# A change to a kernel

A Trainium2 kernel in Tile. Each change is traced through the code before it is run; then its result is given, and at the end why.

## The inputs

From the reference program:

~~~python
D_MODEL = 1024
BATCH = 1
SEQ = 1024
DEPTH = 1
MIX_WIDTH = D_MODEL
DA_WIDTH = MIX_WIDTH // 2
ML_WIDTH = MIX_WIDTH - DA_WIDTH
DA_HEADS = 4
DA_VDIM = DA_WIDTH // DA_HEADS
DA_QKDIM = DA_VDIM // 2
DA_QK_COLS = DA_HEADS * 2 * DA_QKDIM
ML_HEADS = 4
ML_DIM = ML_WIDTH // ML_HEADS
ML_CHUNK = 64
ML_CONV = 4
FFN_CONV = 3
D_FF = 2816
Q_BLOCK = 128
NORM_EPS = 1e-6
IN_SIZES = (DA_QK_COLS, DA_QK_COLS, DA_WIDTH, 2 * ML_WIDTH, ML_WIDTH, ML_WIDTH, ML_HEADS, ML_HEADS)
IN_COLS = DA_QK_COLS * 2 + DA_WIDTH + 4 * ML_WIDTH + 2 * ML_HEADS
kernel_name = "hybrid_diffattn_mlstm_convglu"
_first_inputs = setup_inputs
_narrow_inputs = setup_inputs
~~~

The reference program's inputs, by name, type and shape:

~~~text
x: float32 [1, 1024, 1024]
attn_norm_w: float32 [1, 1024]
w_in: float32 [1, 1024, 3592]
mlstm_conv_w: float32 [1, 4, 1024]
mlstm_conv_b: float32 [1, 1024]
mlstm_igate_b: float32 [1, 4]
mlstm_fgate_b: float32 [1, 4]
lambda_q1: float32 [1, 64]
lambda_k1: float32 [1, 64]
lambda_q2: float32 [1, 64]
lambda_k2: float32 [1, 64]
diff_norm_w: float32 [1, 128]
mlstm_norm_w: float32 [1, 512]
w_out: float32 [1, 1024, 1024]
ffn_norm_w: float32 [1, 1024]
w_up: float32 [1, 1024, 5632]
ffn_conv_w: float32 [1, 3, 5632]
ffn_conv_b: float32 [1, 5632]
w_down: float32 [1, 2816, 1024]
final_norm_w: float32 [1024]
~~~

## The kernel

This version passes the check below. Parts that the changes do not touch are left out, as marked.

~~~python
import math
from contextlib import ExitStack
import numpy as np
import concourse.bass as bass
import concourse.tile as tile
from concourse import bass_utils, mybir
from concourse._compat import with_exitstack
F32 = mybir.dt.float32
F32R = mybir.dt.float32r
I32 = mybir.dt.int32
AF = mybir.ActivationFunctionType
ALU = mybir.AluOpType
PSUM = bass.MemoryType.PSUM
P = 128
S = 1024
D = 1024
NT = S // P
KC = D // P
H = 4
DFF = 2816
NJ = DFF // P
EPS = 1e-6
LAM_INIT = 0.8 - 0.6 * math.exp(-0.3 * 0)
CK = 128 ** -0.5
BIG = 1.0e34
SLOPE = [2.0 ** (-8.0 * (h + 1) / H) for h in range(H)]
LEAD = 5
DLEAD = 4
LAST = ([0, 1, 2], [3])
HELD = 4
YB = 3
RSC = -2.0 ** -13
@with_exitstack
def tile_hybrid(ctx: ExitStack, tc: tile.TileContext, I: dict, out: bass.AP):
    nc = tc.nc
    V = nc.vector
    A = nc.scalar
    PE = nc.tensor
    GP = nc.gpsimd
    cp = ctx.enter_context(tc.tile_pool(name="cp", bufs=1))
    sp = ctx.enter_context(tc.tile_pool(name="sp", bufs=2))
    dp = ctx.enter_context(tc.tile_pool(name="dp", bufs=1, space=bass.MemoryType.DRAM))
    class Scope:
        def __init__(self, name, **kw):
            self.st = ExitStack()
            self.pool = self.st.enter_context(tc.tile_pool(name=name, bufs=1, reuse_waits="tile", **kw))
        def t(self, shape, dt=F32, tag=None, bufs=1):
            return self.pool.tile(shape, dt, name=tag, tag=tag, bufs=bufs)
        def close(self):
            self.st.close()
    wp = Scope("wp")
    def sm8(n=8, name="s8"):
        return sp.tile([P, n], F32, name=name, tag=name)
    def rsqrt(v, n, k=""):
        y = sm8(n, "rs_a" + k)
        V.tensor_scalar(y.bitcast(I32), v.bitcast(I32), -0.5, 1597463007.0, op0=ALU.mult, op1=ALU.add)
        for i in range(3):
            u = sm8(n, "rs_u" + k)
            V.tensor_tensor(u, y, y, op=ALU.mult)
            V.scalar_tensor_tensor(u, u, -0.5, v, op0=ALU.mult, op1=ALU.mult)
            y2 = sm8(n, f"rs_{i}" + k)
            V.scalar_tensor_tensor(y2, u, 1.5, y, op0=ALU.add, op1=ALU.mult)
            y = y2
        return y
    def meps(ss, n, width, k=""):
        v = sm8(n, "mv" + k)
        V.tensor_scalar(v, ss, 1.0 / width, EPS, op0=ALU.mult, op1=ALU.add)
        return v
    cst = cp.tile([P, 4, P], F32, name="cst")
    ident, tri, mask, sel = (cst[:, i, :] for i in range(4))
    par = cp.tile([P, 56], F32, name="par")
# ... lines 72 to 74 left out
    gb = cp.tile([P, 8], F32, name="gb")
    lm = cp.tile([64, 4], F32, name="lm")
    ones = cp.tile([P, P], F32, name="ones")
    GP.memset(ones, 1.0)
    fcw = cp.tile([P, 2 * NJ, 4], F32, name="fcw")
    first = cp.tile([P, 1], F32, name="first")
    A.activation(first, ones[:, 0:1], AF.Tanh)
    V.tensor_scalar(wos[:, 0:4], wos[:, 0:4], 1.0 - LAM_INIT, None, op0=ALU.mult)
    mixed = dp.tile([NT, P, D], F32, name="mixed")
    x2d = dp.tile([NT, P, D], F32, name="x2d")
    actd = dp.tile([NJ, P, S], F32, name="actd")
    def split(dst, src, loeng, scale=None):
        if scale is None:
            A.activation(dst[:, 0, :], src, AF.Copy)
            loeng.tensor_tensor(dst[:, 1, :], src, dst[:, 0, :].bitcast(F32), op=ALU.subtract)
        else:
            A.activation(dst[:, 0, :], src, AF.Copy, scale=scale)
            V.scalar_tensor_tensor(dst[:, 1, :], src, scale, dst[:, 0, :].bitcast(F32), op0=ALU.mult, op1=ALU.subtract)
    def wtile():
        return wp.t([P, 2, 512], F32R, "w", 8)
    HV = (slice(0, 512), slice(512, 1024))
    def wpiece(src, scale, loeng, alloc=wtile):
        f = wp.t([P, 1024], F32, "wf", 2)
        nc.sync.dma_start(f, src)
        hl = []
        for t in HV:
            dst = alloc()
            hl.append(dst)
            split(dst, f[:, t], loeng, scale)
        return hl
# ... lines 105 to 111 left out
    def getw(ahead):
        n = used[0]
        used[0] += 1
        while len(made) < min(n + 1 + ahead, len(specs)):
            made.append(wpiece(*specs[len(made)]))
        return made[n]
    def ahead(n):
        while len(made) < min(used[0] + n, len(specs)):
            made.append(wpiece(*specs[len(made)]))
    def mm3(ps, sh, sl, mh, ml, first, last):
        PE.matmul(ps, sh, mh, start=first, stop=False)
        PE.matmul(ps, sh, ml, start=False, stop=False)
        PE.matmul(ps, sl, mh, start=False, stop=last)
    def mm3b(ps, sh, sl, w, first, last):
        PE.matmul(ps, sh, w[:, 0, :], start=first, stop=False)
        PE.matmul(ps, sl, w[:, 0, :], start=False, stop=False)
        PE.matmul(ps, sh, w[:, 1, :], start=False, stop=last)
    px = Scope("px")
    pr0 = Scope("pr0", side="right")
    pq = Scope("pq", side="right")
    pa = Scope("pa", side="right")
    psA = Scope("psA", space=PSUM)
    flip = [0]
    def small(shape):
        flip[0] ^= 1
        return psA.t(shape, tag="sa" if flip[0] else "sb")
    def big(shape):
        return psA.t(shape, tag="big", bufs=2)
    def mmps():
        return psA.t([P, 512], tag="mm", bufs=2)
    def rotate(n):
        return (mmps, lambda: big([P, 512]), lambda: small([P, 512]))[n % 3]()
    def banks(n):
        if n % 2 == 0:
            b = [big([P, S]) for _ in range(2)]
            return [b[k // 2][:, HV[k % 2]] for k in range(4)]
        return [mmps(), mmps(), small([P, 512]), small([P, 512])]
    XS = [P, 2, 512]
    WHERE = {"B11": (0, 0), "B12": (0, 1), "B21": (1, 0), "B22": (1, 1)}
    xb, raw = {}, {}
    def xbt():
        return px.t(XS, F32R, "xb", 16)
    def load_raw(n, i, tile_, cuts=False):
        a, hf = WHERE[n]
        k = 4 * a + 2 * i
        for c in ([slice(0, 1), slice(1, 2)] if cuts else [slice(0, 2)]):
            nc.sync.dma_start(tile_[:, c, :], I["xT"][:, k + c.start:k + c.stop, HV[hf]])
            if cuts and c.start == 0:
                first_weights()
    def split_x(n, i, f):
        hi, lo = xbt(), xbt()
        for c in range(2):
            k = 4 * WHERE[n][0] + 2 * i + c
            A.activation(hi[:, c, :], f[:, c, :], AF.Copy, scale=anw[:, k:k + 1])
            V.scalar_tensor_tensor(lo[:, c, :], f[:, c, :], anw[:, k:k + 1], hi[:, c, :].bitcast(F32), op0=ALU.mult, op1=ALU.subtract)
        xb.setdefault(n, []).append((hi, lo))
    def block(n, kc):
        return tuple(t[:, kc % 2, :] for t in xb[n][kc // 2])
    def xpart(kc, hf):
        return block(("B11", "B21", "B12", "B22")[kc // 4 + 2 * hf], kc % 4)
    ssx = cp.tile([P, NT], F32, name="ssx")
    wgf = pa.t([P, 512], tag="s", bufs=1)
    wg = wgf[:, 0:KC * 8].rearrange("p (c g) -> p c g", g=8)
    def square(tt):
        f = pa.t([P, S], tag="gs") if tt in (1, 3) else pr0.t([P, S], tag="B0")
        nc.sync.dma_start(f, I["x"][tt])
        A.activation(f, f, AF.Square, accum_out=ssx[:, tt:tt + 1])
    def scale_raw(n):
        for i in range(2):
            for c in range(2):
                k = 4 * WHERE[n][0] + 2 * i + c
                x_ = raw[n][i][:, c, :]
                V.tensor_scalar(x_, x_, anw[:, k:k + 1], None, op0=ALU.mult)
    wl, wt_, wn = [], {}, [0]
    WAHEAD = 6
    def wload(*srcs, spare=False):
        f = pa.t([P, 1024], tag="ta", bufs=4) if spare else wp.t([P, 1024], F32, "wf", 2)
        for s_, t in zip(srcs, HV if len(srcs) == 2 else (slice(0, 1024),)):
            nc.sync.dma_start(f[:, t], s_)
        return f
    def wprep(n):
        while wn[0] < min(n, len(wl)):
            wl[wn[0]](wn[0])
            wn[0] += 1
    def wtake(k, ahead=WAHEAD):
        wprep(k + 1 + ahead)
        return wt_.pop(k)
    def put(k, src, loeng):
        wt_[k] = wtile()
        split(wt_[k], src, loeng)
    shared = {}
    def half_pair(k, j, hf):
        if k == 0:
            nc.sync.dma_start(shared["f"][:, HV[1]], I["w_st"][2][:, HV[0]])
        elif k == 8:
            shared["f"] = shared["f8"]
        elif j % 2 == 0:
            shared["f"] = wload(*(I["w_st"][2 * jj][:, HV[hf]] for jj in (j, j + 1)))
        f = shared["f"][:, HV[j % 2]]
        if k < 2:
            wt_[k] = wtile()
# ... lines 213 to 216 left out
    def first_weights():
        f = shared["f"] = wp.t([P, 1024], F32, "wf", 2)
        nc.sync.dma_start(f[:, HV[0]], I["w_st"][0][:, HV[0]])
    def o_piece(k, i):
        if i % 2 == 0:
            shared["f"] = wload(I["w_mv"][2, i // 2])
        put(k, shared["f"][:, HV[i % 2]], V)
    for hf in range(2):
        wl += [lambda k, j=j, hf=hf: half_pair(k, j, hf) for j in range(4)]
        wl += [lambda k, i=i: o_piece(k, i) for i in range(4 * hf, 4 * hf + 4)]
    PORD = {0: (7, 4, 5, 6, 3)}
    GT, UP = {}, {}
    def pair_piece(k, j, p):
        h0, h1 = HV
# ... lines 231 to 247 left out
    OORD = (7, 4, 5, 6, 3)
    held = {}
    def hold(i):
        d = held[i] = pr0.t([P, 1024], tag="B0") if i else pa.t([P, 1024], tag="ta", bufs=4)
        nc.sync.dma_start(d, I["w_mv"][0, i])
        return d
# ... lines 254 to 274 left out
    def sum_raw(d, x_, y):
        for i in range(2):
            (V if i else GP).tensor_tensor(raw[d][i], raw[x_][i], raw[y][i], op=ALU.subtract)
    def split_sum(n, src, alloc=xbt, loeng=V):
        for f in raw[src]:
            hi, lo = alloc(), alloc()
            A.activation(hi, f, AF.Copy)
            loeng.tensor_tensor(lo, f, hi.bitcast(F32), op=ALU.subtract)
            xb.setdefault(n, []).append((hi, lo))
    RAWT = {"B11": (pq, "mqk", 8), "B12": (pq, "mqk", 8), "B21": (pa, "ta", 4), "B22": (pa, "ta", 4)}
    def get_raw(n, i):
        sc, tag, b = RAWT[n]
        f = sc.t(XS, tag=tag, bufs=b)
        raw.setdefault(n, []).append(f)
        load_raw(n, i, f, (n, i) == ("B11", 0))
        return f
    for i in range(2):
        f = get_raw("B11", i)
        if i == 0:
            wprep(1)
        split_x("B11", i, f)
        wprep(2 + 2 * i)
    scale_raw("B11")
    nc.sync.dma_start(cst, I["cst"])
    nc.sync.dma_start(wg, I["wg"])
    wprep(6)
    for n in ("B21", "B12", "B22"):
        if n == "B22":
            shared["f8"] = wload(*(I["w_st"][2 * jj][:, HV[1]] for jj in (0, 1)))
        for i in range(2):
            f = get_raw(n, i)
        scale_raw(n)
        if n != "B12":
            split_sum(n, n)
        if n == "B12":
            sum_raw("B11", "B12", "B11")
        wprep(8)
    sum_raw("B12", "B22", "B12")
    sum_raw("B22", "B22", "B11")
    sum_raw("B21", "B21", "B22")
    square(0)
    UP[0] = px.t(XS, tag="xb", bufs=16).rearrange("p c t -> p (c t)")
    nc.sync.dma_start(UP[0], I["w_st"][1])
    for tt in range(1, NT):
        square(tt)
    nc.sync.dma_start(gb, I["gb"].partition_broadcast(P))
    nc.sync.dma_start(lm, I["lm"])
    nc.sync.dma_start(fcw, I["fcw"])
    wg16 = pa.t([P, KC, 16], F32R, "wg16")
    V.tensor_copy(wg16[:, :, 0:8], wg)
    V.tensor_tensor(wg16[:, :, 8:16], wg, wg16[:, :, 0:8].bitcast(F32), op=ALU.subtract)
    rstd = cp.tile([P, NT], F32, name="rstd")
    rstdc = cp.tile([P, NT], F32, name="rstdc")
    rstdh = cp.tile([P, NT], F32, name="rstdh")
    RB = pr0.t([P, S], tag="RB")
    def stats():
        r = rsqrt(meps(ssx, NT, D), NT)
        V.tensor_copy(rstd, r)
        V.tensor_scalar(rstdc, r, CK, None, op0=ALU.mult)
        V.tensor_scalar(rstdh, r, 0.5, None, op0=ALU.mult)
        for hf in range(2):
            rbp = small([P, 512])
            for i in range(4):
                tt = hf * 4 + i
                PE.transpose(rbp[:, i * P:(i + 1) * P], rstd[:, tt:tt + 1].broadcast_to([P, P]), ident)
            A.activation(RB[:, hf * 512:(hf + 1) * 512], rbp, AF.Copy)
    def st_mm(ps, w, kc, hf):
        wt = w[kc // 4]
        k = slice(kc % 4 * P, (kc % 4 + 1) * P)
        mm3(ps, wt[:, 0, k], wt[:, 1, k], *xpart(kc, hf), kc == 0, kc == KC - 1)
    PROD = {1: "B11", 2: "B21", 3: "B22", 4: "T4", 5: "T1", 6: "T2", 7: "T3"}
    G = [pq.t([P, S], tag="mqk", bufs=8) for _ in range(4)]
    U = {}
    Tt = [pq.t([P, 2, 512], tag="Tt", bufs=4) for _ in range(4)]
    gs = pa.t([16, S], tag="gs")
    nprod = [0]
    def add(dst, src, ps):
        V.tensor_tensor(dst, src, ps, op=ALU.add)
    def qk_mm(ps, w, p, kc):
        k = slice(kc * P, (kc + 1) * P)
        mm3(ps, w[:, 0, k], w[:, 1, k], *block(PROD[p], kc), kc == 0, kc == 3)
    def tok(tiles, tt):
        return tiles[tt // 2][:, tt % 2, :]
    def od_mm(p, k, n):
        pss = banks(n)
        for kc in range(4):
            w = wtake(k + kc)
            sh, sl = block(PROD[p], kc)
            for tt in range(4):
                t = slice(tt * P, (tt + 1) * P)
                mm3b(pss[tt], sh[:, t], sl[:, t], w, kc == 0, kc == 3)
        return pss
    def gates_mm(*blocks):
        gp = small([16, 512])
        for n, (b, c0) in enumerate(blocks):
            for kc in range(4):
                for m, x_ in enumerate(block(b, kc)):
                    PE.matmul(gp, wg16[:, c0 + kc, :], x_, start=(n, kc, m) == (0, 0, 0), stop=(n, kc, m) == (len(blocks) - 1, 3, 1))
        return gp
    k = 0
    for p in (1, 2):
        for j in (0, 2):
            pss = [rotate(p + j // 2 + 1 if p == 1 else 4 - j // 2) for _ in range(2)]
            ws = [wtake(k + i, 4 if k == 0 else WAHEAD) for i in range(2)]
            for kc in range(4):
                for ps, w in zip(pss, ws):
                    qk_mm(ps, w, p, kc)
            for i in range(2):
                g0, g1 = (G[j + i][:, t] for t in HV)
                if p == 1:
                    A.activation(g1, pss[i], AF.Copy)
                else:
                    add(g0, g1, pss[i])
            k += 2
        pss = od_mm(p, k, p)
        k += 4
        for tt in range(4):
            if p == 1:
                A.activation(tok(Tt, 4 + tt), pss[tt], AF.Copy)
            else:
                add(tok(Tt, tt), tok(Tt, 4 + tt), pss[tt])
        if p == 1:
            split_sum("T4", "B21", loeng=GP)
            split_sum("T3", "B12", lambda: pr0.t(XS, F32R, "vda", 4))
        gp = gates_mm(("B11", 0) if p == 1 else ("B21", 4))
        if p == 1:
            V.tensor_copy(gs[:, HV[0]], gp)
            V.tensor_copy(gs[:, HV[1]], gp)
            split_sum("T1", "B11")
        else:
            add(gs[:, HV[0]], gs[:, HV[0]], gp)
            split_sum("T2", "B22")
    def conv_qk(ct, u):
        V.tensor_tensor(u, u, RB, op=ALU.mult)
        acc = pa.t([P, S], tag="ta", bufs=4)
        A.activation(acc, u, AF.Identity, bias=mcb[:, ct:ct + 1], scale=mcw[:, ct, 3:4])
        for d in (1, 2, 3):
            V.scalar_tensor_tensor(acc[:, d:], u[:, :S - d], mcw[:, ct, 3 - d:4 - d], acc[:, d:], op0=ALU.mult, op1=ALU.add)
        A.activation(u, acc, AF.Silu)
    def sums(p, first, g1, u0, u1, ps):
        if first == 7:
            todo = {4: [(u0, u1)], 5: [(u1, u1), (g1, g1)], 6: [(u0, u0), (u1, u1), (g1, g1)], 3: [(g1, g1)]}
        else:
            todo = {6: [(g1, g1)], 7: [(u0, g1)], 5: [(u1, u0), (g1, g1)], 4: [(u0, u0)], 3: [(g1, g1)]}
        if (first, p) == (7, 7):
            add(u1, g1, ps)
            return
        for dst, src in todo[p]:
            add(dst, src, ps)
    for j in range(4):
        order = PORD.get(j, (6, 7, 5, 4, 3))
        U[j] = pq.t([P, S], tag="mqk", bufs=8)
        for n, p in enumerate(order):
            ps = rotate(5 * j + n)
            w = wtake(k)
            k += 1
            for kc in range(4):
                qk_mm(ps, w, p, kc)
            sums(p, order[0], G[j][:, HV[1]], *(U[j][:, t] for t in HV), ps)
            if (j, p) == (0, 6):
                stats()
        if j == 0:
            gp = gates_mm(("T1", 0), ("B22", 4))
            add(gs[:, HV[1]], gs[:, HV[1]], gp)
        conv_qk(2 * j, G[j])
        conv_qk(2 * j + 1, U[j])
        if j == 0:
            for tt in range(4):
                A.activation(tok(Tt, tt), tok(Tt, tt), AF.Tanh, scale=rstdh[:, tt:tt + 1])
    mq, mk = [[(G if ct % 2 == 0 else U)[ct // 2] for ct in r] for r in (range(4), range(4, 8))]
    def reload(n, tags):
        for i, tag in enumerate(tags):
            f = (pr0 if tag == "B0" else pa).t(XS, tag=tag)
            load_raw(n, i, f)
            split_x(n, i, f)
    vda = []
    def vda_scale():
        for tt in (4, 5, 6, 7, 0, 1, 2, 3):
            A.activation(tok(vda, tt), tok(vda, tt), AF.Copy, scale=rstd[:, tt:tt + 1])
        ahead(1)
    def od_product(n):
        p = OORD[n]
        pss = od_mm(p, k + 4 * n, n)
        if p == 7:
            vda.extend(pr0.t([P, 2, 512], tag="vda", bufs=4) for _ in range(4))
        with tc.high_priority():
            for tt in (2, 3, 0, 1) if n % 2 else range(4):
                sums(p, 7, tok(Tt, 4 + tt), tok(vda, tt), tok(vda, 4 + tt), pss[tt])
    od_product(0)
    od_product(1)
    gtp = small([P, NT, 16])
    for tt in range(NT):
        PE.transpose(gtp[:, tt, :], gs[:, tt * P:(tt + 1) * P], ident[0:16, 0:16])
    gt = pa.t([P, 512], tag="s", bufs=1)[:, 0:NT * 16].rearrange("p (t g) -> p t g", g=16)
    V.tensor_copy(gt, gtp)
    ga = pa.t([P, NT, 8], tag="ga")
    V.tensor_tensor(ga, gt[:, :, 0:8], gt[:, :, 8:16], op=ALU.add)
    V.tensor_tensor(ga, ga, rstd.unsqueeze(2).broadcast_to([P, NT, 8]), op=ALU.mult)
    V.tensor_tensor(ga, ga, gb.unsqueeze(1).broadcast_to([P, NT, 8]), op=ALU.add)
    def c32(name, pool=cp):
        return cp.tile([P, NT * H], F32, name=name) if pool is cp else pa.t([P, NT * H], tag=name)
    def v3(a):
        return a.rearrange("p (t h) -> p t h", h=H)
    it, lf, tmp = c32("it", pa), c32("lf", pa), c32("gtmp", pa)
    V.tensor_copy(v3(it), ga[:, :, 0:4])
    zf = ga[:, :, 4:8]
    V.scalar_tensor_tensor(v3(tmp), zf, -1.0, zf, op0=ALU.mult, op1=ALU.max)
    A.activation(tmp, tmp, AF.Exp, scale=-1.0)
    A.activation(tmp, tmp, AF.Ln, bias=1.0)
    V.scalar_tensor_tensor(v3(lf), zf, 0.0, v3(tmp), op0=ALU.min, op1=ALU.subtract)
    xb["B11"], xb["B21"], xb["B12"] = [], [], []
    reload("B11", ("gs", "gs"))
    od_product(2)
    reload("B21", ("gs", "gs"))
    od_product(3)
    reload("B12", ("gs", "gs"))
    rows, rowi = (pa.t([H, S], tag="ta", bufs=4) for _ in range(2))
    for dst, src in ((rows, lf), (rowi, it)):
        for hf in range(2):
            rp = small([H, 512])
            for i in range(4):
                tt = hf * 4 + i
                PE.transpose(rp[:, i * P:(i + 1) * P], src[:, tt * H:(tt + 1) * H], ident)
            V.tensor_copy(dst[:, hf * 512:(hf + 1) * 512], rp)
    V.tensor_tensor_scan(rowi, rows, rowi, 0.0, op0=ALU.add, op1=ALU.max)
    vda_scale()
    od_product(4)
    mwd = dp.tile([2, NT, H * P], F32, name="mwd")
    def to_rows(k, src):
        tp = small([NT * H, P])
        PE.transpose(tp, src, ident)
        r = pa.t([P, 512], tag="s", bufs=1)[0:NT * H, 0:P]
        V.tensor_copy(r, tp)
        nc.sync.dma_start(mwd[k].rearrange("t (h l) -> (t h) l", h=H), r)
    mbp = small([P, 2, 32])
    for tt in range(NT):
        PE.transpose(mbp[:, 0, tt * H:(tt + 1) * H], rowi[:, tt * P:(tt + 1) * P], ident[0:H, 0:H])
    PE.matmul(mbp[:, 1, :], tri, lf, start=True, stop=True)
    mb = pa.t([P, 2, 32], tag="mb")
    V.tensor_copy(mb, mbp)
    mep = small([P, 2, 32])
    PE.matmul(mep, sel, mb, start=True, stop=True)
    me = pa.t([P, 2, 32], tag="me")
    V.tensor_copy(me, mep)
    Me = c32("Me", pa)
    Mt, gg, wprev, wst, wla, emt = (c32(n) for n in ("Mt", "gg", "wprev", "wst", "wla", "emt"))
    V.tensor_tensor(Mt, mb[:, 0, :], mb[:, 1, :], op=ALU.subtract)
    to_rows(0, Mt)
    V.tensor_tensor(gg, it, mb[:, 1, :], op=ALU.subtract)
    V.tensor_tensor(Me, me[:, 0, :], me[:, 1, :], op=ALU.subtract)
    V.tensor_tensor(wst, gg, Me, op=ALU.subtract)
    A.activation(wst, wst, AF.Exp)
    GP.memset(wprev[:, :H], 0.0)
    V.tensor_tensor(wprev[:, H:], me[:, 0, :28], Mt[:, H:], op=ALU.subtract)
    A.activation(wprev[:, H:], wprev[:, H:], AF.Exp)
    to_rows(1, wprev)
    V.tensor_tensor(wla[:, H:], me[:, 0, :28], Me[:, H:], op=ALU.subtract)
    A.activation(wla[:, H:], wla[:, H:], AF.Exp)
    A.activation(emt, mb[:, 0, :], AF.Exp, scale=-1.0)
    lpr = cp.tile([64, 2], F32, name="lpr")
    V.tensor_tensor(lpr, lm[:, 0:2], lm[:, 2:4], op=ALU.mult)
    lps = small([P, 2])
    PE.matmul(lps, ones[0:64, :], lpr, start=True, stop=True)
    le = cp.tile([P, 2], F32, name="le")
    A.activation(le, lps, AF.Exp)
    nlam = cp.tile([P, 1], F32, name="nlam")
    V.tensor_scalar(nlam, le[:, 1:2], le[:, 0:1], -LAM_INIT, op0=ALU.subtract, op1=ALU.add)
    for tt in range(4, 8):
        A.activation(tok(Tt, tt), tok(Tt, tt), AF.Tanh, scale=rstdh[:, tt:tt + 1])
    pa.close()
    pb = Scope("pb", side="right")
    def mv_proj(w, tts, banks=None):
        pss = [b() for b in banks] if banks else [mmps() for _ in tts]
        for kc in range(KC):
            wt = w[kc // 2][kc % 2]
            for ps, tt in zip(pss, tts):
                t = slice(tt % 4 * P, (tt % 4 + 1) * P)
                sh, sl = xpart(kc, tt // 4)
                mm3b(ps, sh[:, t], sl[:, t], wt, kc == 0, kc == KC - 1)
        return zip(pss, tts)
    ORDER = ([0, 1], [2], [3], [4], [5], [6], [7])
    Cst = pb.t([P, 2, H, 129], tag="Cst")
    vext = []
    def mlstm_chunk(tt):
        ts_ = slice(tt * P, (tt + 1) * P)
        cs = slice(tt * H, (tt + 1) * H)
        DT, nf = pb.t([P, H, P], tag="DT", bufs=2), pb.t([P, H, P], tag="nf", bufs=2)
        ve = vext[tt // 2]
        Co, Cn = Cst[:, (tt + 1) % 2], Cst[:, tt % 2]
        nc.sync.dma_start(DT.rearrange("p h l -> p (h l)"), mwd[0, tt].partition_broadcast(P))
        V.tensor_tensor(DT, DT, mask.unsqueeze(1).broadcast_to([P, H, P]), op=ALU.add)
        for h in range(H):
            A.activation(DT[:, h, :], DT[:, h, :], AF.Exp, bias=gg[:, tt * H + h:tt * H + h + 1], scale=-1.0)
        if tt > 0:
            qw = pb.t([P, H, P], tag="qw")
            nc.sync.dma_start(qw.rearrange("p h l -> p (h l)"), mwd[1, tt].partition_broadcast(P))
            for h in range(H):
                V.tensor_tensor(qw[:, h, :], qw[:, h, :], mq[h][:, ts_], op=ALU.mult)
        if tt < NT - 1:
            kw = pb.t([P, H, P], tag="kw")
            ktp = psA.t([P, H, P], tag="sa")
            for h in range(H):
                PE.transpose(ktp[:, h, :], mk[h][:, ts_], ident)
            V.tensor_tensor(kw, ktp, wst[:, cs].unsqueeze(2).broadcast_to([P, H, P]), op=ALU.mult)
            cup = big([P, H, 256])
            for h in range(H):
                PE.matmul(cup[:, h, 0:129], kw[:, h, :], ve[:, tt % 2, h, :], start=True, stop=True)
            if tt == 0:
                V.tensor_copy(Cn, cup[:, :, 0:129])
# ... lines 584 to 587 left out
        for h in range(H):
            PE.matmul(stp[:, h, :], mk[h][:, ts_], mq[h][:, ts_], start=True, stop=True)
        V.tensor_tensor(DT, stp, DT, op=ALU.mult)
        dsb = sm8(4, "dsb")
        ss = sm8(4, "mss")
        nump = big([P, H, 256])
        for h in range(H):
            PE.matmul(nump[:, h, 0:129], DT[:, h, :], ve[:, tt % 2, h, :], start=True, stop=tt == 0)
            if tt > 0:
                PE.matmul(nump[:, h, 0:129], qw[:, h, :], Co[:, h, :], start=False, stop=True)
        V.tensor_copy(dsb, nump[:, :, 128])
        for h in range(H):
            A.activation(nf[:, h, :], nump[:, h, 0:128], AF.Square, accum_out=ss[:, h:h + 1])
        den, r = sm8(4, "den"), sm8(4, "mr")
        V.scalar_tensor_tensor(den, dsb, -1.0, dsb, op0=ALU.mult, op1=ALU.max)
        V.tensor_tensor(den, den, emt[:, cs], op=ALU.max)
        V.reciprocal(r, den)
        v = sm8(4, "mlv")
        V.tensor_tensor(v, r, r, op=ALU.mult)
        V.tensor_tensor(v, v, ss, op=ALU.mult)
        y = rsqrt(meps(v, 4, 128, "m"), 4, "m")
        f = sm8(4, "mlf")
        V.scalar_tensor_tensor(f, y, 0.5, r, op0=ALU.mult, op1=ALU.mult)
# ... lines 611 to 617 left out
        for ps, tt in mv_proj(w, tts, (bank, bank) if tts == ORDER[0] else None):
# ... lines 619 to 629 left out
    B0 = pr0.t([P, S], tag="B0")
# ... lines 631 to 633 left out
    def qk_units(h):
        hd = Head()
        def alloc():
            for n in ("qs0", "qs1", "ks0", "ks1", "kl"):
                setattr(hd, n, pat.t([P, S], F32R, n, 2))
        def proj(which, hf):
            if hf == 0:
                if which == "q":
# ... lines 642 to 663 left out
    def attn_scores(h, qt):
        hd = heads[h]
        L = (qt + 1) * P
# ... lines 667 to 688 left out
    def attn_out(h, qt):
        e = st[h]
        L = (qt + 1) * P
# ... lines 692 to 709 left out
        A.activation(o, ops, AF.Square, accum_out=e["ss"][:, qt:qt + 1])
# ... lines 711 to 716 left out
        V.tensor_tensor(v, r0, r0, op=ALU.mult)
# ... lines 718 to 720 left out
        V.tensor_tensor(f, y, r0, op=ALU.mult)
        o = e["O", q0 // 4][:, q0 % 4:q0 % 4 + n, :]
        GP.tensor_tensor(o, o, f.unsqueeze(2).broadcast_to([P, n, P]), op=ALU.mult)
        nc.sync.dma_start(mixed[q0:q1, :, h * P:(h + 1) * P].rearrange("t p d -> p t d"), o)
    x2 = []
    def mixT(tt, half, bank):
        m = pmx.t([P, 512], tag="mx", bufs=2)
        nc.sync.dma_start(m, mixed[tt, :, half * 512:(half + 1) * 512])
        tps = bank()
        for i in range(4):
            PE.transpose(tps[:, i * P:(i + 1) * P], m[:, i * P:(i + 1) * P], ident)
        t = pmx.t([P, 2, 512], F32R, "mxT", 2)
        A.activation(t[:, 0, :], tps, AF.Copy)
        V.tensor_tensor(t[:, 1, :], tps, t[:, 0, :].bitcast(F32), op=ALU.subtract)
        return t
    def oproj(t, w, hf, ps):
        for i in range(4):
            k = slice(i * P, (i + 1) * P)
            mm3b(ps, t[:, 0, k], t[:, 1, k], w[i][hf], i == 0, i == 3)
    w_oml = []
    def add_proj(tt, t, w):
        xx = x2[tt]
        for hf in range(2):
            ps = mmps()
            oproj(t, w, hf, ps)
            c = slice(hf * 512, (hf + 1) * 512)
            V.tensor_tensor(xx[:, c], xx[:, c], ps, op=ALU.add)
    def load_x2(tt):
        xx = px2.t([P, D], tag="x2a" if tt < 4 else "x2b", bufs=4)
        nc.sync.dma_start(xx, I["x"][tt])
        x2.append(xx)
    def oml_unit(tt):
        if tt == 0:
            w_oml.extend(getw(0) for i in range(4))
        load_x2(tt)
        add_proj(tt, mixT(tt, 1, mmps), w_oml)
# ... lines 757 to 784 left out
    V.tensor_scalar(fnw, fnw, RSC, None, op0=ALU.mult)
    def rms(xx, sq):
        ss = sm8(1, "ss2")
        A.activation(sq, xx, AF.Square, accum_out=ss)
        return newton(meps(ss, 1, D, "x"))
    def newton(v):
        y = sm8(1, "rx_0")
        V.tensor_scalar(y.bitcast(I32), v.bitcast(I32), -0.5, 1597463007.0, op0=ALU.mult, op1=ALU.add)
        for i, c in enumerate((3.0, 12.0, 768.0)):
            u, y2 = sm8(1, "rx_u"), sm8(1, f"rx_{i + 1}")
            V.scalar_tensor_tensor(u, y, v, y, op0=ALU.mult, op1=ALU.mult)
            V.scalar_tensor_tensor(y2, u, -c, y, op0=ALU.add, op1=ALU.mult)
            y = y2
        return y
    ys = {}
    def norm2a(tt):
        xx = x2[tt]
        nc.sync.dma_start(x2d[tt], xx)
        y = ys[tt] = px2.t([P, D], tag="y2", bufs=YB)
        r = rms(xx, y)
        V.scalar_tensor_tensor(y, xx, r, fnw, op0=ALU.mult, op1=ALU.mult)
    BS = [P, 4, 512]
    hb = {n: tuple(ph0.t(BS, F32R, "hb", 4) for _ in range(2)) for n in ("B11", "B21")}
    TS = [P, 2, 512]
    raw = {n: [phn.t(TS, tag="raw", bufs=5) for _ in range(2)] for n in ("R1", "R2")}
    def norm2b(tt):
        y = ys.pop(tt)
        hf, q = tt // 4, slice(tt % 4 * P, (tt % 4 + 1) * P)
        tps = big([P, KC, P]) if tt < NT - 1 else None
        t0, t1 = (tps[:, 0:4, :], tps[:, 4:8, :]) if tps is not None else (small([P, 4, P]) for _ in range(2))
        for i, tp in enumerate((t0, t1)):
            for c in range(4):
                kc = 4 * i + c
                PE.transpose(tp[:, c, :], y[:, kc * P:(kc + 1) * P], ident)
        t0, t1 = ([t[:, 0:2, :], t[:, 2:4, :]] for t in (t0, t1))
        if hf == 0:
            for n, r, tp in (("B11", "R1", t0), ("B21", "R2", t1)):
                for i in range(2):
                    hi, lo = (b[:, 2 * i:2 * i + 2, q] for b in hb[n])
                    A.activation(hi, tp[i], AF.Copy)
                    A.activation(raw[r][i][:, :, q], tp[i], AF.Copy)
                    V.tensor_tensor(lo, tp[i], hi.bitcast(F32), op=ALU.subtract)
            return
        if tt == 4:
            hb["B22"] = tuple(phn.t(BS, F32R, "B22" + n) for n in "hl")
            raw.update({n: [px2.t(TS, tag="x2a", bufs=4) for _ in range(2)] for n in ("R3", "R4")})
        for i in range(2):
            r1, r2, r3, r4 = (raw[n][i][:, :, q] for n in ("R1", "R2", "R3", "R4"))
            V.tensor_tensor(r1, t0[i], r1, op=ALU.subtract)
            V.tensor_tensor(r3, t1[i], r1, op=ALU.subtract)
        for i in range(2):
            r1, r2, r3, r4 = (raw[n][i][:, :, q] for n in ("R1", "R2", "R3", "R4"))
            hi, lo = (b[:, 2 * i:2 * i + 2, q] for b in hb["B22"])
            A.activation(r4, t1[i], AF.Copy)
            A.activation(hi, t1[i], AF.Copy)
            V.tensor_tensor(r4, r4, t0[i], op=ALU.subtract)
            V.tensor_tensor(lo, t1[i], hi.bitcast(F32), op=ALU.subtract)
            GP.tensor_tensor(r2, r2, r3, op=ALU.subtract)
    lot = [lambda: phn.t(TS, F32R, "raw", 5), lambda: px2.t(TS, F32R, "x2a", 4)]
    place = iter([0, 1, 1, 1, 1, 0, 0, 0])
    def split_sum(n):
        hb[n] = [], []
        for f in raw[{"T1": "R1", "T2": "R3", "T3": "R4", "T4": "R2"}[n]]:
            hi, lo = phn.t(TS, F32R, "th", 8), lot[next(place)]()
            A.activation(hi, f, AF.Copy)
            V.tensor_tensor(lo, f, hi.bitcast(F32), op=ALU.subtract)
            hb[n][0].append(hi)
            hb[n][1].append(lo)
    def block(n, kc):
        h, l = hb[n]
        return tuple(b[kc // 2][:, kc % 2, :] if isinstance(b, list) else b[:, kc, :] for b in hb[n])
    PROD = {1: "B11", 2: "B21", 3: "B22", 4: "T4", 5: "T1", 6: "T2", 7: "T3"}
    order = [(1, 0), (2, 0), (1, 1), (2, 1)] + [(p, j) for j in range(2) for p in (6, 7, 5, 4, 3)]
    order += [(p, j) for j in range(2, NJ) for p in (1, 2, 6, 7, 5, 4, 3)]
    gate, upw, sums, wsp = {}, {}, {}, {}
    def prep(n):
        p, j = order[n]
        h0, h1 = HV
        if p == 1:
            gate[j] = wp.t([P, 1024], F32, "wf", 2)
            nc.sync.dma_start(gate[j], I["w_up"][j, 0])
            src = gate[j][:, h0]
        elif p == 2:
            src = gate[j][:, h1]
        else:
            if j not in upw:
                g, u = gate[j], pf.t([P, 1024], F32, "wu", 2)
                nc.sync.dma_start(u, I["w_up"][j, 1])
                s1, s2 = (pf.t([P, 512], F32, "s", 4) for _ in range(2))
                GP.tensor_tensor(s1, u[:, h0], u[:, h1], op=ALU.add)
                GP.tensor_tensor(s2, s1, g[:, h0], op=ALU.subtract)
                GP.tensor_tensor(u[:, h0], g[:, h0], u[:, h0], op=ALU.subtract)
                upw[j] = u
                sums[j] = (s1, s2)
            if p == 3:
                GP.tensor_tensor(gate[j][:, h1], gate[j][:, h1], sums[j][1], op=ALU.subtract)
            src = {3: gate[j][:, h1], 4: upw[j][:, h1], 5: sums[j][0], 6: sums[j][1], 7: upw[j][:, h0]}[p]
        dst = wsp[n] = wtile()
        split(dst, src, V if j < 2 or p < 3 else GP)
    prepped = [0]
    def prep_to(n):
        while prepped[0] < min(n, len(order)):
            prep(prepped[0])
            prepped[0] += 1
    UG, UU = {}, {}
    def product(n):
        p, j = order[n]
        prep_to(n + 1)
        w = wsp.pop(n)
        ps = (mmps, lambda: big([P, 512]), lambda: small([P, 512]))[n % 3 if n >= 4 else n % 2]()
        for kc in range(4):
            k = slice(kc * P, (kc + 1) * P)
            mm3(ps, w[:, 0, k], w[:, 1, k], *block(PROD[p], kc), kc == 0, kc == 3)
        if p == 1:
            UG[j] = px2.t([P, S], tag="x2b", bufs=4)
        elif p == 7:
            UU[j] = px2.t([P, S], tag="x2b", bufs=4)
        g0, g1 = (UG[j][:, t] for t in HV)
        u0, u1 = (UU[j][:, t] for t in HV) if j in UU else (None, None)
        if p == 1:
            A.activation(g1, ps, AF.Copy)
        for dst, src in {2: [(g0, g1)], 6: [(g1, g1)], 7: [(u0, g1)], 5: [(u1, u0), (g1, g1)], 4: [(u0, u0)], 3: [(g1, g1)]}.get(p, []):
            V.tensor_tensor(dst, src, ps, op=ALU.add)
        if p == 3:
            gated(j)
    def conv(j, which, u):
        cw = fcw[:, which * NJ + j, :]
        y = px2.t([P, S], tag="y2", bufs=YB)
        A.activation(y, u, AF.Identity, bias=cw[:, 3:4], scale=cw[:, 2:3])
        V.scalar_tensor_tensor(y[:, 1:], u[:, :S - 1], cw[:, 1:2], y[:, 1:], op0=ALU.mult, op1=ALU.add)
        V.scalar_tensor_tensor(y[:, 2:], u[:, :S - 2], cw[:, 0:1], y[:, 2:], op0=ALU.mult, op1=ALU.add)
        return y
    def gated(j):
        yg = conv(j, 0, UG.pop(j))
        A.activation(yg, yg, AF.Silu)
        yu = conv(j, 1, UU.pop(j))
        V.tensor_tensor(yg, yg, yu, op=ALU.mult)
        (A if j == NJ - 1 else nc.sync).dma_start(actd[j], yg)
    w_da = [getw(0) for i in range(4)]
    bank = lambda: small([P, 512])
    units = [(tt, 1, w_oml) for tt in range(NT - HELD, NT)] + [(tt, 0, w_da) for tt in range(NT)]
    for tt in range(NT - HELD, NT):
        load_x2(tt)
    nxt = mixT(*units[0][:2], mmps)
    for n, (tt, half, w) in enumerate(units):
        if n == HELD:
            prep_to(2)
        cur = nxt
        if n + 1 < len(units):
            nxt = mixT(*units[n + 1][:2], bank)
        add_proj(tt, cur, w)
        if half == 0:
            norm2a(tt)
            if tt:
                norm2b(tt - 1)
    prep_to(4)
    for n in range(4):
        product(n)
        if n == 0:
            with tc.high_priority():
                norm2b(NT - 1)
    pmx.close()
    pf = Scope("pf")
    for n, b in enumerate(("T2", "T3", "T1", "T4")):
        split_sum(b)
        prep_to(5 + n)
    for n in range(4, len(order)):
        prep_to(n + LEAD)
        product(n)
    wdown, acts = (v.rearrange("(i k) p c -> k p i c", k=2) for v in (I["w_down"], actd))
    FAM = {"A11": (acts, 0, 0), "A12": (acts, 1, 0), "A21": (acts, 0, 1), "A22": (acts, 1, 1)}
    FAM.update({"B11": (wdown, 0, 0), "B12": (wdown, 0, 1), "B21": (wdown, 1, 0), "B22": (wdown, 1, 1)})
    CH = (range(0, 6), range(6, 11))
    blk = {}
    def load(tl, *parts):
        for at, c, name, i0, i1 in parts:
            src, k, h = FAM[name]
            lo = CH[c][0]
            nc.sync.dma_start(tl[:, at:at + i1 - i0, :], src[k, :, lo + i0:lo + i1, HV[h]])
            for i in range(i0, i1):
                blk[c, name, i] = tl[:, at + i - i0, :]
    def hbt():
        return ph0.t(BS, F32R, "hb", 4).bitcast(F32)
    load(hbt(), (0, 0, "A11", 0, 4))
    load(hbt(), (0, 0, "B11", 0, 4))
    load(hbt(), (0, 0, "A11", 4, 6), (2, 0, "B11", 4, 6))
    load(hbt(), (0, 0, "A12", 0, 4))
    pf.close()
    px2.close()
    phn.close()
    pd = Scope("pd")
    def fam(tag, n=6):
        return pd.t([P, n, 512], tag=tag)
    x2 = [pd.t([P, D], tag="x2", bufs=8) for _ in range(NT)]
    fin = pd.t([P, D], tag="fin")
    acc = {(1, tt): pd.t([P, 512], tag="acc1", bufs=4) for tt in range(4)}
    w2 = [pd.t([P, 2, 512], F32R, "w2", 2) for _ in range(2)]
    f1, f2 = fam("f1", 4), fam("f2", 4)
    acc.update({(7, tt): pd.t([P, 512], tag="acc7", bufs=4) for tt in range(4)})
    f3, f4, f5, f6 = (fam(f"f{i}") for i in (3, 4, 5, 6))
    load(f1, (0, 0, "B21", 0, 4))
    for i in range(0, 6, 2):
        load(f4, (i, 0, "B12", i, i + 2))
        load(f3, (i, 0, "A21", i, i + 2))
    load(f2, (0, 0, "A12", 4, 6), (2, 0, "B21", 4, 6))
    load(f5, (0, 0, "B22", 0, 6))
    for tt in range(4):
        nc.sync.dma_start(x2[tt], x2d[tt])
    load(f6, (0, 0, "A22", 0, 6))
    for tt in range(4, NT):
        nc.sync.dma_start(x2[tt], x2d[tt])
    nc.sync.dma_start(fin, I["final_norm"].partition_broadcast(P))
    V.tensor_scalar(fin, fin, RSC, None, op0=ALU.mult)
    OPS = {1: ("A11", "B11"), 2: ("A12", "B21"), 7: ("A11", "B12"), 5: ("A21", "B11"), 6: ("A11", "B11"), 4: ("A22", "B21"), 3: ("A12", "B22")}
    SUMS = {2: (("B11", "B12", "B11", ALU.subtract), ("A11", "A11", "A21", ALU.subtract)),
            7: (("B12", "B22", "B12", ALU.subtract), ("A21", "A21", "A22", ALU.add)),
            6: (("A11", "A22", "A11", ALU.subtract), ("B11", "B22", "B11", ALU.subtract)),
            4: (("B21", "B21", "B11", ALU.subtract), ("A12", "A12", "A11", ALU.subtract))}
    steps = [(c, p, i) for c in range(2) for p in (1, 2, 7, 5, 6, 4, 3) for i in range(len(CH[c]))]
    dops, ext = {}, []
    dp_ = [0]
    def dprep_to(n):
        while dp_[0] < min(n, len(steps)):
            c, p, i = steps[dp_[0]]
            for dst, x, y, op in SUMS.get(p, ()):
                (V if (c, p, dst) == (0, 2, "B11") else GP).tensor_tensor(blk[c, dst, i], blk[c, x, i], blk[c, y, i], op=op)
            last = (c, p) == (1, 3) and i > 2
            if last and not ext:
                e4, e3 = pd.t([P, 6, 512], F32R, "f4"), pd.t([P, 6, 512], F32R, "f3")
                ext.extend([e4[:, 0:2, :], e4[:, 2:4, :], e4[:, 4:6, :], e3[:, 0:2, :]])
            at = (lambda: w2.pop(0) if w2 else pd.t([P, 2, 512], F32R, "w2", 2)) if dp_[0] % 5 == 4 else wtile
            dops[dp_[0]] = [ext.pop(0) if last else at() for _ in range(2)]
            for dst, name in zip(dops[dp_[0]], OPS[p]):
                split(dst, blk[c, name, i], V)
            dp_[0] += 1
    def dmm(ps, k, tt, first, last):
        s_, m_ = dops[k]
        t = slice(tt * P, (tt + 1) * P)
        mm3b(ps, s_[:, 0, t], s_[:, 1, t], m_, first, last)
    def add(dst, x, y=None):
        V.tensor_tensor(dst, dst if y is None else x, x if y is None else y, op=ALU.add)
    def evac(c, p, tt, ps):
        h0, h1 = HV
# ... lines 1028 to 1030 left out
        elif p in (1, 7):
            add(acc[p, tt], ps)
        for dst in {1: [c11], 2: [c11], 5: [c12, c22], 6: [acc[1, tt]], 4: [c21], 3: [c12]}.get(p, ()):
# ... lines 1034 to 1040 left out
    def half(tt, h, part):
        j = pd.t([P, 512], tag="junk", bufs=2)
        A.activation(j, x2[tt][:, HV[h]], AF.Square, accum_out=part)
    part1, part2 = cp.tile([P, NT], F32, name="part1"), cp.tile([P, NT], F32, name="part2")
    def half1(tt, h):
        half(tt, h, part1[:, tt:tt + 1])
        xx = x2[tt][:, HV[h]]
        GP.tensor_tensor(xx, xx, fin[:, HV[h]], op=ALU.mult)
# ... lines 1049 to 1053 left out
        for tt in tts:
# ... lines 1055 to 1062 left out
        for i, tt in enumerate(tts):
# ... lines 1064 to 1073 left out
        c, p, _ = steps[k]
# ... lines 1075 to 1123 left out
    def stat(w):
        return w.reshape(KC, P, -1, P).transpose(2, 1, 0, 3)
    def mov(w):
        return w.reshape(4, 2, P, 512).transpose(0, 2, 1, 3).reshape(4, P, 1024)
# ... lines 1128 to 1135 left out
    wu = np.asarray(i["w_up"])[0]
    a["w_up"] = np.stack([stat(wu[:, :DFF]), stat(wu[:, DFF:])], 1).reshape(NJ, 2, P, 1024)
    a["w_down"] = np.asarray(i["w_down"])[0].reshape(NJ, P, 1024)
    def col(v):
        return np.asarray(v).reshape(-1, P).T
# ... lines 1141 to 1157 left out
def kernel(**inputs):
    import concourse.bacc as _bacc
    from concourse.bass_utils import run_bass_kernel_spmd as _run
    arrays = {f"in_{k}_dram": v for k, v in layout(inputs).items()}
    nc = _bacc.Bacc("TRN2", target_bir_lowering=False, num_devices=1)
    I = {k[3:-5]: nc.dram_tensor(k, v.shape, mybir.dt.from_np(v.dtype), kind="ExternalInput").ap() for k, v in arrays.items()}
    out = nc.dram_tensor("out_0_dram", (NT, P, D), F32, kind="ExternalOutput").ap()
    with tile.TileContext(nc) as tc:
        tile_hybrid(tc, I, out)
    r = _run(nc, [arrays], core_ids=[0])
    return r.results[0]["out_0_dram"].reshape(1, S, D)
~~~

## The check

Each version is built for the chip and then run in the instruction-level simulator with its race detector on. The run must end, and the outputs must be finite and agree with the reference within bounds. A version can fail by a data race, a semaphore race, a deadlock, NaN or inf, wrong values, a read of memory that it has not written, or a refusal by the build. The simulator fills memory that was never written with NaN and refuses most reads of bytes that still belong to an earlier tile. Tile gives a tile its slot at its first write; tiles of one tag take their slots in the order in which the code first writes them, while other ready work may be reordered; a deadlock over slots is found when the kernel is built. The race detector takes semaphore waits and drains, with what follows from them, as order. Queue order serves between TensorE's matmuls and transposes, except in the row-tile case below; on another engine it does not order a compute instruction's write after an earlier compute instruction's read, whatever the distance. It also counts as data races, when nothing orders them, two engines on one PSUM bank and 32-partition quadrant, reads included; two matmuls from different row tiles of one tiling mode into one bank and quadrant; and two Pool instructions in which different Q7 cores both read or both write the same 16 partitions, the cores being counted from each operand's start partition. A wait on an engine's compute instruction covers its earlier compute instructions. Most reads of SBUF or PSUM bytes last written under another tensor's name are refused, padding included.

## Change 1, to the kernel above

~~~diff
--- before.py
+++ after.py
@@ -173,7 +173,7 @@
     wgf = pa.t([P, 512], tag="s", bufs=1)
     wg = wgf[:, 0:KC * 8].rearrange("p (c g) -> p c g", g=8)
     def square(tt):
-        f = pa.t([P, S], tag="gs") if tt in (1, 3) else pr0.t([P, S], tag="B0")
+        f = pa.t([P, S], tag="gs") if tt == 1 else pr0.t([P, S], tag="B0")
         nc.sync.dma_start(f, I["x"][tt])
         A.activation(f, f, AF.Square, accum_out=ssx[:, tt:tt + 1])
     def scale_raw(n):
@@ -315,8 +315,12 @@
     square(0)
     UP[0] = px.t(XS, tag="xb", bufs=16).rearrange("p c t -> p (c t)")
     nc.sync.dma_start(UP[0], I["w_st"][1])
-    for tt in range(1, NT):
-        square(tt)
+    SQ = {(2, 2): 1, 2: 1, (0, 0, 7): 1, (0, 0, 4): 1, (0, 0, 5): 1, (0, 0, 6): 1}
+    left = list(range(1, NT))
+    def squares(n):
+        for _ in range(n):
+            square(left.pop(0))
+    squares(1)
     nc.sync.dma_start(gb, I["gb"].partition_broadcast(P))
     nc.sync.dma_start(lm, I["lm"])
     nc.sync.dma_start(fcw, I["fcw"])
@@ -355,7 +359,7 @@
         mm3(ps, w[:, 0, k], w[:, 1, k], *block(PROD[p], kc), kc == 0, kc == 3)
     def tok(tiles, tt):
         return tiles[tt // 2][:, tt % 2, :]
-    def od_mm(p, k, n):
+    def od_mm(p, k, n, between=None):
         pss = banks(n)
         for kc in range(4):
             w = wtake(k + kc)
@@ -363,6 +367,8 @@
             for tt in range(4):
                 t = slice(tt * P, (tt + 1) * P)
                 mm3b(pss[tt], sh[:, t], sl[:, t], w, kc == 0, kc == 3)
+            if between and kc == 0:
+                between()
         return pss
     def gates_mm(*blocks):
         gp = small([16, 512])
@@ -376,6 +382,7 @@
         for j in (0, 2):
             pss = [rotate(p + j // 2 + 1 if p == 1 else 4 - j // 2) for _ in range(2)]
             ws = [wtake(k + i, 4 if k == 0 else WAHEAD) for i in range(2)]
+            squares(SQ.get((p, j), 0))
             for kc in range(4):
                 for ps, w in zip(pss, ws):
                     qk_mm(ps, w, p, kc)
@@ -386,7 +393,12 @@
                 else:
                     add(g0, g1, pss[i])
             k += 2
+            if (p, j) == (2, 0):
+                gp = gates_mm(("B11", 0))
+                V.tensor_copy(gs[:, HV[0]], gp)
+                V.tensor_copy(gs[:, HV[1]], gp)
         pss = od_mm(p, k, p)
+        squares(SQ.get(p, 0))
         k += 4
         for tt in range(4):
             if p == 1:
@@ -396,12 +408,10 @@
         if p == 1:
             split_sum("T4", "B21", loeng=GP)
             split_sum("T3", "B12", lambda: pr0.t(XS, F32R, "vda", 4))
-        gp = gates_mm(("B11", 0) if p == 1 else ("B21", 4))
         if p == 1:
-            V.tensor_copy(gs[:, HV[0]], gp)
-            V.tensor_copy(gs[:, HV[1]], gp)
             split_sum("T1", "B11")
         else:
+            gp = gates_mm(("B21", 4))
             add(gs[:, HV[0]], gs[:, HV[0]], gp)
             split_sum("T2", "B22")
     def conv_qk(ct, u):
@@ -421,6 +431,12 @@
             return
         for dst, src in todo[p]:
             add(dst, src, ps)
+    def convs(j):
+        conv_qk(2 * j, G[j])
+        conv_qk(2 * j + 1, U[j])
+        if j == 0:
+            for tt in range(4):
+                A.activation(tok(Tt, tt), tok(Tt, tt), AF.Tanh, scale=rstdh[:, tt:tt + 1])
     for j in range(4):
         order = PORD.get(j, (6, 7, 5, 4, 3))
         U[j] = pq.t([P, S], tag="mqk", bufs=8)
@@ -428,19 +444,19 @@
             ps = rotate(5 * j + n)
             w = wtake(k)
             k += 1
+            squares(SQ.get((0, j, p), 0))
             for kc in range(4):
                 qk_mm(ps, w, p, kc)
             sums(p, order[0], G[j][:, HV[1]], *(U[j][:, t] for t in HV), ps)
-            if (j, p) == (0, 6):
+            if (j, p) == (1, 6):
                 stats()
+            if (j, n) == (1, 0):
+                convs(0)
         if j == 0:
             gp = gates_mm(("T1", 0), ("B22", 4))
             add(gs[:, HV[1]], gs[:, HV[1]], gp)
-        conv_qk(2 * j, G[j])
-        conv_qk(2 * j + 1, U[j])
-        if j == 0:
-            for tt in range(4):
-                A.activation(tok(Tt, tt), tok(Tt, tt), AF.Tanh, scale=rstdh[:, tt:tt + 1])
+        if j:
+            convs(j)
     mq, mk = [[(G if ct % 2 == 0 else U)[ct // 2] for ct in r] for r in (range(4), range(4, 8))]
     def reload(n, tags):
         for i, tag in enumerate(tags):
@@ -452,9 +468,9 @@
         for tt in (4, 5, 6, 7, 0, 1, 2, 3):
             A.activation(tok(vda, tt), tok(vda, tt), AF.Copy, scale=rstd[:, tt:tt + 1])
         ahead(1)
-    def od_product(n):
+    def od_product(n, between=None):
         p = OORD[n]
-        pss = od_mm(p, k + 4 * n, n)
+        pss = od_mm(p, k + 4 * n, n, between)
         if p == 7:
             vda.extend(pr0.t([P, 2, 512], tag="vda", bufs=4) for _ in range(4))
         with tc.high_priority():
@@ -489,16 +505,17 @@
     od_product(3)
     reload("B12", ("gs", "gs"))
     rows, rowi = (pa.t([H, S], tag="ta", bufs=4) for _ in range(2))
-    for dst, src in ((rows, lf), (rowi, it)):
-        for hf in range(2):
-            rp = small([H, 512])
-            for i in range(4):
-                tt = hf * 4 + i
-                PE.transpose(rp[:, i * P:(i + 1) * P], src[:, tt * H:(tt + 1) * H], ident)
-            V.tensor_copy(dst[:, hf * 512:(hf + 1) * 512], rp)
-    V.tensor_tensor_scan(rowi, rows, rowi, 0.0, op0=ALU.add, op1=ALU.max)
+    def gate_rows():
+        for dst, src in ((rows, lf), (rowi, it)):
+            for hf in range(2):
+                rp = small([H, 512])
+                for i in range(4):
+                    tt = hf * 4 + i
+                    PE.transpose(rp[:, i * P:(i + 1) * P], src[:, tt * H:(tt + 1) * H], ident)
+                V.tensor_copy(dst[:, hf * 512:(hf + 1) * 512], rp)
+        V.tensor_tensor_scan(rowi, rows, rowi, 0.0, op0=ALU.add, op1=ALU.max)
     vda_scale()
-    od_product(4)
+    od_product(4, gate_rows)
     mwd = dp.tile([2, NT, H * P], F32, name="mwd")
     def to_rows(k, src):
         tp = small([NT * H, P])
@@ -562,14 +579,14 @@
         ve = vext[tt // 2]
         Co, Cn = Cst[:, (tt + 1) % 2], Cst[:, tt % 2]
         nc.sync.dma_start(DT.rearrange("p h l -> p (h l)"), mwd[0, tt].partition_broadcast(P))
-        V.tensor_tensor(DT, DT, mask.unsqueeze(1).broadcast_to([P, H, P]), op=ALU.add)
+        (GP if tt > 5 else V).tensor_tensor(DT, DT, mask.unsqueeze(1).broadcast_to([P, H, P]), op=ALU.add)
         for h in range(H):
             A.activation(DT[:, h, :], DT[:, h, :], AF.Exp, bias=gg[:, tt * H + h:tt * H + h + 1], scale=-1.0)
         if tt > 0:
             qw = pb.t([P, H, P], tag="qw")
             nc.sync.dma_start(qw.rearrange("p h l -> p (h l)"), mwd[1, tt].partition_broadcast(P))
             for h in range(H):
-                V.tensor_tensor(qw[:, h, :], qw[:, h, :], mq[h][:, ts_], op=ALU.mult)
+                (GP if tt > 5 else V).tensor_tensor(qw[:, h, :], qw[:, h, :], mq[h][:, ts_], op=ALU.mult)
         if tt < NT - 1:
             kw = pb.t([P, H, P], tag="kw")
             ktp = psA.t([P, H, P], tag="sa")
@@ -854,28 +871,35 @@
         h, l = hb[n]
         return tuple(b[kc // 2][:, kc % 2, :] if isinstance(b, list) else b[:, kc, :] for b in hb[n])
     PROD = {1: "B11", 2: "B21", 3: "B22", 4: "T4", 5: "T1", 6: "T2", 7: "T3"}
-    order = [(1, 0), (2, 0), (1, 1), (2, 1)] + [(p, j) for j in range(2) for p in (6, 7, 5, 4, 3)]
-    order += [(p, j) for j in range(2, NJ) for p in (1, 2, 6, 7, 5, 4, 3)]
+    order = [(1, 0), (2, 0), (1, 1), (2, 1), (1, 2)] + [(p, j) for j in range(2) for p in (6, 7, 5, 4, 3)]
+    order += [(p, j) for j in range(2, NJ) for p in (1, 2, 6, 7, 5, 4, 3) if (p, j) != (1, 2)]
     gate, upw, sums, wsp = {}, {}, {}, {}
+    def up_sums(j):
+        h0, h1 = HV
+        g, u = gate[j], pf.t([P, 1024], F32, "wu", 2)
+        nc.sync.dma_start(u, I["w_up"][j, 1])
+        s1, s2 = (pf.t([P, 512], F32, "s", 4) for _ in range(2))
+        GP.tensor_tensor(s1, u[:, h0], u[:, h1], op=ALU.add)
+        GP.tensor_tensor(s2, s1, g[:, h0], op=ALU.subtract)
+        GP.tensor_tensor(u[:, h0], g[:, h0], u[:, h0], op=ALU.subtract)
+        upw[j] = u
+        sums[j] = (s1, s2)
     def prep(n):
         p, j = order[n]
         h0, h1 = HV
-        if p == 1:
+        if (p == 1) != (j == 2) and p < 3:
             gate[j] = wp.t([P, 1024], F32, "wf", 2)
             nc.sync.dma_start(gate[j], I["w_up"][j, 0])
+        if p == 1 and j == 2:
+            src = pf.t([P, 512], F32, "s", 4)
+            nc.sync.dma_start(src, I["w_up"][j, 0][:, h0])
+        elif p == 1:
             src = gate[j][:, h0]
         elif p == 2:
             src = gate[j][:, h1]
         else:
             if j not in upw:
-                g, u = gate[j], pf.t([P, 1024], F32, "wu", 2)
-                nc.sync.dma_start(u, I["w_up"][j, 1])
-                s1, s2 = (pf.t([P, 512], F32, "s", 4) for _ in range(2))
-                GP.tensor_tensor(s1, u[:, h0], u[:, h1], op=ALU.add)
-                GP.tensor_tensor(s2, s1, g[:, h0], op=ALU.subtract)
-                GP.tensor_tensor(u[:, h0], g[:, h0], u[:, h0], op=ALU.subtract)
-                upw[j] = u
-                sums[j] = (s1, s2)
+                up_sums(j)
             if p == 3:
                 GP.tensor_tensor(gate[j][:, h1], gate[j][:, h1], sums[j][1], op=ALU.subtract)
             src = {3: gate[j][:, h1], 4: upw[j][:, h1], 5: sums[j][0], 6: sums[j][1], 7: upw[j][:, h0]}[p]
@@ -938,17 +962,20 @@
             if tt:
                 norm2b(tt - 1)
     prep_to(4)
+    pmx.close()
+    pf = Scope("pf")
     for n in range(4):
         product(n)
         if n == 0:
             with tc.high_priority():
+                prep_to(6)
                 norm2b(NT - 1)
-    pmx.close()
-    pf = Scope("pf")
     for n, b in enumerate(("T2", "T3", "T1", "T4")):
         split_sum(b)
-        prep_to(5 + n)
-    for n in range(4, len(order)):
+        prep_to(6 + n)
+        if n == 0:
+            product(4)
+    for n in range(5, len(order)):
         prep_to(n + LEAD)
         product(n)
     wdown, acts = (v.rearrange("(i k) p c -> k p i c", k=2) for v in (I["w_down"], actd))
@@ -983,11 +1010,10 @@
     acc.update({(7, tt): pd.t([P, 512], tag="acc7", bufs=4) for tt in range(4)})
     f3, f4, f5, f6 = (fam(f"f{i}") for i in (3, 4, 5, 6))
     load(f1, (0, 0, "B21", 0, 4))
-    for i in range(0, 6, 2):
-        load(f4, (i, 0, "B12", i, i + 2))
-        load(f3, (i, 0, "A21", i, i + 2))
+    load(f4, (0, 0, "B12", 0, 6))
+    load(f5, (0, 0, "B22", 0, 6))
     load(f2, (0, 0, "A12", 4, 6), (2, 0, "B21", 4, 6))
-    load(f5, (0, 0, "B22", 0, 6))
+    load(f3, (0, 0, "A21", 0, 6))
     for tt in range(4):
         nc.sync.dma_start(x2[tt], x2d[tt])
     load(f6, (0, 0, "A22", 0, 6))
~~~

### Trace

1. Inventory, in diff order.
 - `square`: only tt 1 uses pa "gs"; tt 3 moves to pr0 "B0".
 - `SQ`/`squares`: one square now, six later.
 - `od_mm` gains `between` after kc 0.
 - `gates_mm(("B11", 0))` and both `gs` copies move to (p, j) == (2, 0).
 - `stats()` and the first convs move to j 1, n 0.
 - `gate_rows` moves inside `od_product(4)`.
 - `order` takes (1, 2) to index 4; `prep` loads half of gate 2 into pf "s"; `up_sums` is split out.
 - `pf` opens before the first products; `prep_to(6)` is placed inside n 0.
 - The f3, f4 and f5 loads are merged and reordered.

2. Square count. `left` is 1..7. `squares(1)` runs tt 1. In the loop over p in (1,2), j in (0,2), `SQ.get((p, j), 0)` gives 1 only at (2,2): tt 2. `SQ.get(p, 0)` gives 1 at p 2: tt 3. In j 0, keys (0,0,7), (0,0,4), (0,0,5), (0,0,6) run tt 4..7. The total is 7, with no pop of an empty list, and each column of `ssx` is written once.

3. Does any reader of `rstd`, `rstdh` or `RB` come before `stats`? For j 1 the order is (6,7,5,4,3), so p 6 is n 0. `if (j, p) == (1, 6): stats()` stands before `if (j, n) == (1, 0): convs(0)`. Then `convs(0)` reads `RB` in `conv_qk` and `rstdh` in Tanh, both written. All seven later squares precede `stats` in code, and square(0) is earlier. `if j: convs(j)` gives j 1, 2, 3 once each. `ga` and `vda_scale` are later still. G[0] and U[0] are complete after the five products of j 0.

4. "gs" and "B0" slots. "gs": square(1), then the `gs` tile first written at (2,0), then the reloads. The square's f is released by its own ACT instruction. "B0": squares 0, 2..7, each a DMA and one ACT. `hold` also takes "B0". `od_piece` is left out. The wl order is 16 pieces, 20 pair pieces, then the od pieces from 36; the last square is issued at k 19, where `wtake` prepares only through piece 25 or 26. So od pieces come after every square.

5. "xb" has 16 slots: B11 4, B21 4, B22 4, UP[0] 1, T4 4 makes 17, T1 21, T2 25. T4's last tile and the four of T1 need B11's four tiles and more. Does the later B11 gate read close a cycle, since T1 is written in code before it? That gates group needs `wg16`, the B11 tiles and a `small` bank. Rotate(4) at (2,0) is big, so the previous smalls are od_mm p 1's banks, evacuated into Tt by ACT. Its copies need only `gs`, free after square(1). Nothing there needs T4 or T1.

6. T4's fourth tile can take one of B11's slots, but T1 then needs four more: three from B11, and one from B21 or UP[0]. B21's last readers are od_mm of p 2 and `gates_mm(("B21", 4))`; neither reads T1. T1 is first needed by the j 0 product p 5. The code-order count is unchanged from before: only the moment of the B11 release is later. T2 still needs B21 and one more, UP[0]; the lines of `pair_piece` are left out, but products 7 and 4 of j 0 read T3 and T4, not T2, so its pieces can advance.

7. PSUM tag order. The smalls for p 1 and 2 keep their sequence: two rotated, two banks, gates, gates. At j 1, rotate(5) is small; its `sums` evacuation precedes the two smalls of `stats`, and that group is closed. No open bank is shared.

8. Values of gs. Both halves get the B11 product before `add(gs[:, HV[0]], ...)` with B21 and the later T1/B22 add. The xb["B11"] list is reset only much later. Same sums.

9. "ta" for `convs(0)`: `wtake(21)` runs before it and may prepare one more pair piece. Those pieces are released by preparation and by matmuls of j 1 and 2, which read xb and w tiles, none of them conv outputs. The wait goes one way only. U[1] is taken before `convs(0)`: mqk holds 4 raw, 4 G and 4 U in 8 slots, and U[1] takes a raw one released by T3 or T1.

10. `gate_rows` within `od_product(4)`. banks(4) is two big tiles, four banks; the transposes use sa/sb. The accumulation groups there stay in other banks, so `start` of a transpose clears nothing of them. rows and rowi are written before `rowi` is read by the transposes for `mbp`. All 56 pieces are prepared by k+15, so no "ta" piece falls between. `vda_scale` still comes before the adds.

11. GP operands. DT, mask, qw and mq are all SBUF, 128 partitions from 0; GP has no PSUM operand. The same core serves the same partitions, and Tile orders the DMA, GP and ACT or PE accesses. Part of `mlstm_chunk` is left out, but not these lines.

12. Up order. The length remains 154. `(p == 1) != (j == 2) and p < 3`: (1,0), (1,1), (2,2), (1,3) load the gate; (2,0) and (1,2) do not. (1,2) loads `I["w_up"][j, 0][:, h0]`, [128, 512], into an "s" tile, and splits it at once. gate[2] is loaded at index 15, before (6,2) at 16. Its wf slot comes from gate[0], last read at prep 9. "s": one temporary plus two for j 0 is 3 of 4; j 1 at index 10 reuses the temporary's slot and another. Prep indices 4 and up run only after `pf = Scope("pf")`.

13. "x2b" has 4: UG0, UG1, UG2, UU0 (index 6), then UU1 at 11, after `gated(0)` at 9. UU2 at 17 follows `gated(1)` at 14. The w ring: after `prep_to(6)`, at most 6 live of 8; in the split loop indices 5..8 are live. Product 4 reads hb["B11"] and takes a big bank.

14. Down loads. f4 gets B12 0..6, f3 A21 0..6, f5 B22 0..6, f2 and f6 as before; each blk key (0, name, i) is still set. Shapes are [128, 6, 512] on both sides. The actd readers depend on earlier DRAM writes, which Tile tracks; the Trainium skill says that only the completion semaphore orders such DMAs.

15. Weighing. No fault is found. The riskiest new access is T1's write into xb slots while B11 is still to be read at (2,0); it closes because `gates_mm(("B11", 0))` needs no T1 or T4 tile. The remaining risk is slot pressure in the hidden piece functions. The forecast is a pass.

Verdict before the run: it passes the check (chance of passing: 85 in 100).

### Result

The version passed the check.

## Why change 1 passed

A near version deadlocked:

~~~text
DeadlockException: Deadlock detected!
Tile gs_553 (needed by I-554, InstDMACopy from kernel.py::177) is waiting for a slot of tag 'gs' (without tag= or offset=, a tile's tag is its name) of pool 'pa' (bufs=1); all of that tag's slots are held by gs_231.
Tile B0_995 (needed by I-996, InstDMACopy from kernel.py::252) is waiting for a slot of tag 'B0' (without tag= or offset=, a tile's tag is its name) of pool 'pr0' (bufs=1); all of that tag's slots are held by B0_831.
Tile wf_1033 (needed by I-1034, InstDMACopy from kernel.py::190) is waiting for a slot of tag 'wf' (without tag= or offset=, a tile's tag is its name) of pool 'wp' (bufs=2); all of that tag's slots are held by wf_829, wf_939.
[cut]
~~~

From that version to this one (the hunks that bear on the fault; 8 others are left out):

~~~diff
--- before.py
+++ after.py
@@ -174,5 +174,5 @@
     wg = wgf[:, 0:KC * 8].rearrange("p (c g) -> p c g", g=8)
     def square(tt):
-        f = pa.t([P, S], tag="gs") if tt in (1, 3) else pr0.t([P, S], tag="B0")
+        f = pa.t([P, S], tag="gs") if tt == 1 else pr0.t([P, S], tag="B0")
         nc.sync.dma_start(f, I["x"][tt])
         A.activation(f, f, AF.Square, accum_out=ssx[:, tt:tt + 1])
@@ -316,5 +316,5 @@
     UP[0] = px.t(XS, tag="xb", bufs=16).rearrange("p c t -> p (c t)")
     nc.sync.dma_start(UP[0], I["w_st"][1])
-    SQ = {2: 2, (0, 0, 7): 1, (0, 0, 4): 1, (0, 0, 5): 1, (0, 0, 6): 1}
+    SQ = {(2, 2): 1, 2: 1, (0, 0, 7): 1, (0, 0, 4): 1, (0, 0, 5): 1, (0, 0, 6): 1}
     left = list(range(1, NT))
     def squares(n):
~~~

The place that could break is tag "gs" of pool pa, with one slot. The moved `V.tensor_copy(gs[:, HV[0]], gp)` at (p, j) == (2, 0) gives that slot to the long-lived `gs` tile. It keeps the slot until the transposes into `gtp`, after `od_product(1)`. Any "gs" tile first written in between must wait that long.

Of the squares, change 1 leaves only `square(1)` there, by `if tt == 1`, and it runs before the copies. Tiles 2 to 7 use "B0", which each square's own ACT instruction frees.

The near version kept `tt in (1, 3)` with `SQ = {2: 2, ...}`, so `square(3)` came after `od_mm` of p 2, hence after the gate copies, whether that version had them at the end of p 1 or at (2, 0); its hunk for them is not printed. The message shows it: gs_553, needed by the DMA from kernel.py::177 (the one in `square`), waits for a slot held by gs_231. The kernel before the change ran every square ahead of the gate copies.

The closing of the cycle is likely rather than printed. `stats` needs column 3 of `ssx`, the convolutions need `RB`, and later work that must precede the release of `gs` needs tiles queued behind them. The B0_995 and wf_1033 waits would then be followers. The deciding rule is the stated slot rule: a slot is taken at first write, in code order within a tag. No program came out of the near build.

On a chip. No chip run of this version is shown, and a pass in the simulator leaves that open.

The trace in hindsight. The forecast was right. Step 4 holds the deciding fact: "gs" is used by `square(1)`, then the `gs` tile, then the reloads. It only lists that order. It does not say that a square placed after the copies at (2,0) would wait for `gs` itself, and step 15 names the xb slots as the riskiest place instead.

One number is loose: step 4's "through piece 25 or 26". `wtake(19)` calls `wprep(26)`, so the last piece is 25; the conclusion stands. The other counts agree on recount.

Step 9 is wrong that U[1] is taken before `convs(0)`. Only its `pq.t` call stands there; for j 1 the p 6 product writes only G[1], and U[1] is first written by the `sums` of p 7, which the code places after `convs(0)`. A slot is taken at the first write, so U[1] takes its slot then; the conclusion is not affected.

Steps 4 and 6 partly rested on the left-out lines of `od_piece` and `pair_piece`. The pass settles for the build the open doubt about slot pressure there.

To carry over. When short-lived loads that share a one-slot tag are delayed past the first write of a long-lived tile of that tag, check that none of them is first written between that write and the tile's last read, above all if the last read depends on their result.
